# A change to a kernel

A Trainium2 kernel in raw Bass for eight cores. Each change is traced through the code before it is run; then its result is given, and at the end why.

## The inputs

From the reference program:

~~~python
D_MODEL = 1024
BATCH = 32
SEQ = 2048
DEPTH = 2
N_MIXERS = 2
N_MEM = 256
HG_HEADS = 8
HG_DK = D_MODEL // HG_HEADS
HG_DV = D_MODEL // HG_HEADS
D_MIX = HG_HEADS * HG_DV
HG_CHUNK = 16
CONV_WIDTH = 3
XA_HEADS = 4
XA_DH = 128
D_XA = XA_HEADS * XA_DH
D_IN = 4 * D_MIX + D_XA
D_CAT = D_MIX + D_XA
N_HGRN = (DEPTH + 1) // 2
N_CONV = DEPTH // 2
DN_ALPHA = (2 * DEPTH) ** 0.25
DN_BETA = (8 * DEPTH) ** -0.25
LN_EPS = 1e-5
RMS_EPS = 1e-5
kernel_name = "hgrn2_shortconv_memxattn_deepnorm_hybrid"
def setup_inputs(seed: int = 0) -> dict:
    key = jax.random.key(seed)
    ks = jax.random.split(key, 14)
    f32 = jnp.float32
    x = jax.random.normal(ks[0], (BATCH, SEQ, D_MODEL), f32)
    mem = jax.random.normal(ks[1], (BATCH, N_MEM, D_MODEL), f32)
    w_in = jax.random.normal(ks[2], (DEPTH, D_MODEL, D_IN), f32) * D_MODEL ** -0.5
    w_out = jax.random.normal(ks[3], (DEPTH, D_CAT, D_MODEL), f32) * (D_CAT ** -0.5 * DN_BETA)
    ln_g = 1.0 + 0.02 * jax.random.normal(ks[4], (DEPTH, D_MODEL), f32)
    ln_b = 0.02 * jax.random.normal(ks[5], (DEPTH, D_MODEL), f32)
    hgrn_lb_logits = 0.1 * jax.random.normal(ks[6], (N_HGRN + 1, D_MIX), f32)
    hgrn_norm_w = 1.0 + 0.02 * jax.random.normal(ks[7], (N_HGRN, HG_DV), f32)
    conv_w = jax.random.normal(ks[8], (N_CONV, CONV_WIDTH, D_MIX), f32) * CONV_WIDTH ** -0.5
    mem_ln_g = 1.0 + 0.02 * jax.random.normal(ks[9], (D_MODEL,), f32)
    mem_ln_b = 0.02 * jax.random.normal(ks[10], (D_MODEL,), f32)
    w_mem_kv = jax.random.normal(ks[11], (D_MODEL, 2 * D_XA), f32) * D_MODEL ** -0.5
    return {"x": x, "mem": mem, "w_in": w_in, "w_out": w_out, "ln_g": ln_g, "ln_b": ln_b,
            "hgrn_lb_logits": hgrn_lb_logits, "hgrn_norm_w": hgrn_norm_w, "conv_w": conv_w,
            "mem_ln_g": mem_ln_g, "mem_ln_b": mem_ln_b, "w_mem_kv": w_mem_kv}
~~~

## The kernel

This version passes the check below. Parts that the changes do not touch are left out, as marked.

~~~python
import numpy as np
from contextlib import ExitStack
import concourse.bass as bass
import concourse.mybir as mybir
from concourse.bass_utils import run_bass_kernel_spmd
F32 = mybir.dt.float32
BF16 = mybir.dt.bfloat16
AF = mybir.ActivationFunctionType
ALU = mybir.AluOpType
AX = mybir.AxisListType
D = 1024
DIN = 4608
# ... lines 13 to 20 left out
NRING = 12
NXR = 3
# ... lines 23 to 28 left out
class Queue:
    def __init__(self, eng):
        self.eng = eng
        self.met = {}
    def wait_ge(self, sem, value):
        if value > self.met.get(sem.name, 0):
            self.eng.wait_ge(sem, value)
            self.met[sem.name] = value
# ... lines 37 to 46 left out
SEMS = (
# ... lines 48 to 50 left out
    + ["cast_dve", "cast_act", "cast_pool"]
# ... lines 52 to 54 left out
    + ["lng0", "lng1", "lngm", "lbsub", "param", "lbl", "lbsig", "lbp", "ones", "cmask", "mhalf", "rmseps", "tmpf", "identf", "ident"]
    + ["lf", "en", "ed", "dgx", "scan", "rho", "dsub", "dgd", "carry", "ktb", "qtb", "k_tr", "ub", "state", "sq", "rs", "rg",
# ... lines 57 to 59 left out
class Kernel:
# ... lines 61 to 67 left out
    def sb(self, es, name, shape, dt):
        return es.enter_context(self.nc.sbuf_tensor(name, list(shape), dt))
    def ps(self, es, name, shape, dt):
        return es.enter_context(self.nc.psum_tensor(name, list(shape), dt))
    def schedule(self):
        nsb = self.nsb
        self.steps = 8 * nsb + 17
        self.mems, self.mem_at, self.tiles, self.tile_at, self.kv_at = [], {}, [], {}, {}
        for g in range(self.steps):
            i, s = divmod(g, 8)
            l, sb = (0, i) if s >= 4 else (1, i - 2)
            if 0 <= sb < nsb:
                self.mem_at[g] = len(self.mems)
                self.mems.append((g, l, sb, s % 4))
            l, sb, tt = (1, i - 3, 3) if s == 0 else (0, i - 1, s - 1) if s < 5 else (1, i - 2, s - 5)
            if 0 <= sb < nsb:
                self.tile_at[g] = len(self.tiles)
                self.tiles.append((g, l, sb, tt))
# ... lines 86 to 90 left out
        self.job_at = {g: j for j, (g, kind, n) in enumerate(self.jobs)}
        self.job_of = {(kind, n): j for j, (g, kind, n) in enumerate(self.jobs)}
        self.bf_no = {}
        for j, (g, kind, n) in enumerate(self.jobs):
            if kind == 0 or self.tiles[n][1] == 0:
                self.bf_no[j] = len(self.bf_no)
        for q in range(self.nseq):
            self.kv_at[8 * self.nsub * q - 2 if q else 3] = q
        self.parts = []
        for g in range(self.steps):
            self.parts += [(g, key) for key in self.parts_of(g)]
        self.first = {}
        for n, (g, key) in enumerate(self.parts):
# ... lines 104 to 107 left out
    def number_loads(self):
        self.part_value, self.back_value = {}, {}
        loads, backs = [0] * NRING, [0] * NRING
        for n, (g, key) in enumerate(self.parts):
# ... lines 112 to 118 left out
    def plan_staging(self):
        start = {}
        for n, (g, key) in enumerate(self.parts):
            start.setdefault(g, n)
        plan = []
        for key, n in self.first.items():
            g = self.parts[n][0]
            late = 0
            if n >= NRING:
                gp = self.parts[n - NRING][0]
                front = (gp in range(8 * self.nsb)) * 3 + (gp >= 1) + (gp in self.mem_at)
                late = int(gp == g - 1 and n - NRING - start[gp] >= front)
            plan.append((g - 1, late, 0, n, "part"))
        for i in range(12):
            plan.append((7 + i // 6, 1, 1, i, "wo0"))
            plan.append((16 + i // 3, 1, 1, i, "wo1"))
        plan.sort()
        first = [p for p in plan if p[0] < 0]
# ... lines 137 to 143 stand in the diff
        for f, (g, late, order, n, kind) in enumerate(plan):
# ... lines 145 to 154 stand in the diff
            uses[slot] += 1
            self.items.append((kind, n, eng, counts[eng], slot, 16 * uses[slot], last[slot]))
            last[slot] = f
            self.cast_at.setdefault((g, late), []).append(f)
        self.cast_total = counts
    def parts_of(self, g):
        keys = []
        u, ub, uc = self.head(g), self.head(g - 1), self.group(g)
        if u is not None:
            keys += [(0, u % 8, 1), (0, u % 8, 0)]
        if ub is not None:
            keys += [(0, ub % 8, 3)]
        if g in self.mem_at:
            _, l, sb, h = self.mems[self.mem_at[g]]
            keys += [(l, 8, h)]
        if u is not None:
# ... lines 171 to 174 left out
            keys += [(2, 0, i) for i in range(8)]
        return keys
    def head(self, g):
        return g if 0 <= g < 8 * self.nsb else None
    def group(self, g):
        return g - 13 if 0 <= g - 13 < 8 * self.nsb else None
    def cat_row(self, l, sb, r):
        if r < 3:
            return 15 * l + 2 * r + sb % 2, sb - 2
        return 15 * l + r + 3, sb - 1
def io_tensors(k):
    nc, nt = k.nc, k.nseq * k.slen
    k.x_d = nc.dram_tensor("x", [nt, D], F32, kind="ExternalInput").ap()
    k.mem_d = nc.dram_tensor("mem", [k.nseq * NMEM, D], F32, kind="ExternalInput").ap()
    k.win_d = nc.dram_tensor("w_in", [2, 9, 4, 128, 1024], F32, kind="ExternalInput").ap()
# ... lines 190 to 198 stand in the diff
    k.y_d = nc.dram_tensor("y", [nt, D], F32, kind="ExternalOutput").ap()
    k.winB = nc.dram_tensor("winB", [2, 9, 4, 128, 1024], BF16, kind="Internal").ap()
    k.woutB = nc.dram_tensor("woutB", [2, 4, 128, 3072], BF16, kind="Internal").ap()
    k.wkvB = nc.dram_tensor("wkvB", [8, 128, 1024], BF16, kind="Internal").ap()
    k.memn_d = nc.dram_tensor("memn", [k.nseq * NMEM, D], BF16, kind="Internal").ap()
    k.x1_d = nc.dram_tensor("x1", [nt, D], F32, kind="Internal").ap()
def tiles(k, es):
    k.ones = k.sb(es, "ones", [128, 128], BF16)
    k.cmask = k.sb(es, "cmask", [128, 128], F32)
    k.lng = [k.sb(es, f"lng{l}", [128, D], F32) for l in range(2)]
    k.lnb = [k.sb(es, f"lnb{l}", [128, D], F32) for l in range(2)]
    k.lbp = k.sb(es, "lbp", [128, 3, 8], F32)
    k.convw = k.sb(es, "convw", [128, 3, 8], F32)
    k.small = k.sb(es, "small", [128, 3], F32)
    k.normw, k.mhalf, k.rmseps = k.small[:, 0:1], k.small[:, 1:2], k.small[:, 2:3]
# ... lines 214 to 221 left out
    k.xr = [k.sb(es, f"xr{i}", [128, D], F32) for i in range(NXR)]
    k.xsb = [k.sb(es, f"xsb{i}", [128, D], BF16) for i in range(2)]
    k.xbb = [k.sb(es, f"xbb{i}", [128, D], BF16) for i in range(2)]
# ... lines 225 to 239 left out
    k.lbl = k.sg[:, 0:16].rearrange("p (r h) -> p r h", r=2)
# ... lines 241 to 258 left out
    k.bank["D"] = k.pS[:, 0, :]
# ... lines 260 to 262 left out
    k.stage = [k.perm[0][:], k.perm[1][:], k.KV[:, 1, :].bitcast(F32), k.memT[:].rearrange("p k t -> p (k t)").bitcast(F32),
# ... lines 264 to 272 left out
    g, kind, n = k.jobs[job]
    return k.tiles[n] if kind == 1 else None
def bf_gone(k, job):
    x = k.bf_no[job]
# ... lines 277 to 281 left out
def cast_target(k, kind, n, slot):
# ... lines 283 to 286 left out
    if kind == "wo0":
        return wo_piece(k, n)
    return k.stage[slot].bitcast(BF16)[:, 0:1024]
def wait_cast(k, q, f):
    kind, n, eng, value, slot, arrived, before = k.items[f]
# ... lines 292 to 300 left out
def tensor_program(k, pe):
    T, S, F = k.nc.tensor, k.sem, k.fills
# ... lines 303 to 308 left out
    def next_part(b, name):
        n = part_no[0]
        part_no[0] += 1
        k.part_fill.append((b, name))
        if n in k.item_of_part:
            kind, _, eng, value = k.items[k.item_of_part[n]][:4]
            pe.wait_ge(S["cast_" + eng], value)
# ... lines 316 to 324 left out
    def hgrn_scores(u):
        pe.wait_ge(S["ktb"], u + 1)
        pe.wait_ge(S["qtb"], u + 1)
        p = open_bank("D", ("sc", u))
# ... lines 329 to 339 left out
    def x_transpose(tt):
        b = "EFGH"[tt]
        p = open_bank(b, ("xt", tt)).bitcast(BF16).rearrange("p (k t) -> p k t", k=8)
        kind, _, eng, value = k.items[tt + (tt > 0)][:4]
        pe.wait_ge(S["cast_" + eng], value)
# ... lines 345 to 358 left out
    def hgrn_v(u, xT):
        w = next_part("A", ("v", u))
        p = open_bank("A", ("v", u))
# ... lines 362 to 365 left out
    def hgrn_o(u):
        p = open_bank("G", ("o", u))
        pe.wait_ge(S["drained_D"], F["sc", u])
        pe.wait_ge(S["ub"], u + 1)
# ... lines 370 to 377 left out
    def hgrn_ss(u):
        p = open_bank("F", ("ss", u))
        pe.wait_ge(S["sq"], u + 1)
        T.matmul(p, lhsT=k.ones[:], rhs=k.sqb[:], start=True, stop=True).then_inc(S["full_F"], 1)
    def mem_scores(m):
# ... lines 383 to 387 left out
        for half, b in enumerate("DE"):
            p = open_bank(b, ("s", m, half))
            for t in range(2):
                ts = slice((2 * half + t) * 128, (2 * half + t + 1) * 128)
# ... lines 392 to 399 left out
        for mc in range(2):
            mm = T.matmul(p, lhsT=mem_values(k, q)[:, mc, h * 128:(h + 1) * 128], rhs=PT[:, mc], start=(mc == 0), stop=(mc == 1))
        mm.then_inc(S["full_H"], 1)
    def out_half(n, half):
        g, l, sb, tt = k.tiles[n]
        b = "BC"[half]
        p = open_bank(b, ("y", l, sb, tt, half))
        pe.wait_ge(S["drained_H"], F["pv", k.mem_no[l, sb, 3]])
        if l == 0:
            pe.wait_ge(S["drained_G"], F["o", 8 * sb + 7])
        else:
            pe.wait_ge(S["cat1"], 8 * sb + 8)
        loads = sum(1 for i in range(1, n + 1) if k.tiles[i][1] != k.tiles[i - 1][1])
        for j in range(12):
            if j % 6 == 0:
# ... lines 415 to 421 stand in the diff
    def keys_values(q):
        pe.wait_ge(S["mem_tr"], 16 * (q + 1))
        for i in range(8):
            b = "HE"[i % 2]
            w = next_part(b, ("kv", q, i))
            p = open_bank(b, ("kv", q, i))
            if i < 4:
                for kc in range(8):
                    mm = T.matmul(p[:, 0:256], lhsT=w[:, kc, :], rhs=k.memT[:, kc, :], start=(kc == 0), stop=(kc == 7))
            else:
                for mc in range(2):
                    for kc in range(8):
                        mm = T.matmul(p[:, mc * 128:(mc + 1) * 128], lhsT=k.memT[:, kc, mc * 128:(mc + 1) * 128], rhs=w[:, kc, :], start=(kc == 0), stop=(kc == 7))
            mm.then_inc(S["full_" + b], 1)
    pe.wait_ge(S["ones"], 1)
# ... lines 437 to 441 left out
    for g in range(k.steps):
        u, ub, uc = k.head(g), k.head(g - 1), k.group(g)
        m, mb, n = k.mem_at.get(g), k.mem_at.get(g - 1), k.tile_at.get(g)
        if u is not None:
# ... lines 446 to 450 left out
            project("A", ("zf", u), xT)
            project("B", ("zq", u), xT)
        if ub is not None and ub < KEYS_PE:
            key_transpose(ub)
        if ub is not None:
            project("C", ("zg", ub), k.xTa[ub // 8 % 2])
            hgrn_scores(ub)
            hgrn_states(ub)
        if m is not None:
            l, sb = k.mems[m][1:3]
            if l == 1:
                for sem, value in rows_there(k, sb):
                    pe.wait_ge(sem, value)
            project("F", ("q", m), (k.xTa, k.xTb)[l][sb % 2])
        if u is not None:
            hgrn_v(u, xT)
        if n is not None:
            out_half(n, 0)
        if ub is not None:
            hgrn_o(ub)
        if m is not None:
# ... lines 472 to 478 stand in the diff
        if uc is not None:
            sb = uc // 8
# ... lines 481 to 486 stand in the diff
        if g in k.kv_at:
            keys_values(k.kv_at[g])
# ... lines 489 to 498 stand in the diff
        A.activation(out=k.thf[:], in_=bank["A"], func=AF.Tanh, scale=0.5).then_inc(S["drained_A"], 1)
    def query(u):
        act.wait_ge(S["qtb"], u)
        act.wait_ge(S["full_B"], F["zq", u])
        A.activation(out=k.qf[:], in_=bank["B"], func=AF.Silu).then_inc(S["drained_B"], 1)
    def gate(u):
        if u >= 1:
            act.wait_ge(S["drained_G"], F["o", u - 1])
        act.wait_ge(S["full_C"], F["zg", u])
        A.activation(out=k.gf[:], in_=bank["C"], func=AF.Silu).then_inc(S["drained_C"], 1)
    def log_forget(u):
        h = u % 8
        act.wait_ge(S["qtb"], u)
        act.wait_ge(S["drained_A"], F["zf", u])
        A.activation(out=k.lf[:], in_=k.thf[:], func=AF.Ln, scale=k.lbp[:, 0, h:h + 1], bias=k.lbp[:, 1, h:h + 1]).then_inc(S["lf"], 1)
    def values(u):
# ... lines 515 to 517 left out
        A.copy(out=k.vb[u % 2][:], in_=bank["A"]).then_inc(S["drained_A"], 1)
    def decays(u):
        act.wait_ge(S["ktb"], u)
        act.wait_ge(S["dsub"], u + 1)
        A.activation(out=k.En[:], in_=k.lf[:], func=AF.Exp, scale=-1.0).then_inc(S["en"], 1)
        act.wait_ge(S["en"], u + 1)
        A.activation(out=k.lf[:], in_=k.lf[:], func=AF.Exp).then_inc(S["ed"], 1)
        act.wait_ge(S["dgd"], u + 1)
        A.activation(out=k.dg[u % 2][:, 4:8], in_=k.dg[u % 2][:, 0:4], func=AF.Exp).then_inc(S["dgx"], 1)
    def squares(u):
# ... lines 528 to 530 left out
        A.activation(out=k.sqb[:], in_=bank["G"], func=AF.Square).then_inc(S["sq"], 1)
    def rms(u):
        act.wait_ge(S["rg"], u)
        act.wait_ge(S["full_F"], F["ss", u])
        A.activation(out=k.rs[:], in_=bank["F"], func=AF.Ln, scale=1.0 / 128.0, bias=k.rmseps).then_inc(S["drained_F"], 1)
        act.wait_ge(S["drained_F"], F["ss", u])
        A.activation(out=k.rs[:], in_=k.rs[:], func=AF.Exp, scale=-0.5).then_inc(S["rs"], 1)
    def mem_query(m):
# ... lines 539 to 541 left out
        A.activation(out=k.qx[:], in_=bank["F"], func=AF.Copy, scale=XA_SCALE).then_inc(S["drained_F"], 1)
    def mem_exp(m):
# ... lines 544 to 546 left out
        for t in range(4):
            b = "DE"[t // 2]
            e = A.activation(out=k.P[:, t, :], in_=bank[b][:, t % 2 * 256:(t % 2 + 1) * 256], func=AF.Exp, bias=k.nmax[:, t:t + 1], accum_out=k.xsum[:, t:t + 1])
            if t % 2 == 1:
                e.then_inc(S["drained_" + b], 1)
    def mem_row(m):
# ... lines 553 to 557 left out
        A.copy(out=out, in_=bank["H"]).then_inc(S["drained_H"], 1)
    def conv_b(uc):
# ... lines 560 to 562 left out
        A.copy(out=k.bcp[:], in_=bank["A"]).then_inc(S["drained_A"], 1)
    def conv_tap2(uc):
# ... lines 565 to 567 left out
        A.activation(out=k.cv[:], in_=k.ubuf[:, 2:ST + 2], func=AF.Copy, scale=k.convw[:, 2, c:c + 1]).then_inc(S["cv0"], 1)
    def conv_gate(uc):
        act.wait_ge(S["cat1"], uc)
        act.wait_ge(S["full_C"], F["zs", uc])
        A.activation(out=k.sg[:], in_=bank["C"], func=AF.Silu).then_inc(S["drained_C"], 1)
    def bf_rows(job):
        x = k.bf_no[job]
        if x >= 2:
            act.wait_ge(S[f"bf_gone{x % 2}"], 16 * (x // 2))
        act.wait_ge(S["lnout"], job + 1)
        A.copy(out=k.xbb[x % 2][:], in_=k.xr[job % NXR][:]).then_inc(S["xbb"], 1)
    def keys_values(q):
        if q == 1:
            act.wait_ge(S["cast_pool"], k.cast_total["pool"])
# ... lines 582 to 586 left out
        for i in range(8):
            b = "HE"[i % 2]
            act.wait_ge(S["full_" + b], F["kv", q, i])
            if i < 4:
                A.copy(out=mem_keys(k, q, i), in_=bank[b][:, 0:256]).then_inc(S["drained_" + b], 1)
            else:
                h = i - 4
                A.copy(out=mem_values(k, q)[:, :, h * 128:(h + 1) * 128], in_=bank[b][:, 0:256].rearrange("p (m j) -> p m j", m=2)).then_inc(S["drained_" + b], 1)
    def casts(g, late):
        for f in k.cast_at.get((g, late), ()):
            kind, n, eng, value, slot = k.items[f][:5]
            if eng == "act":
                wait_cast(k, act, f)
                A.copy(out=cast_target(k, kind, n, slot), in_=k.stage[slot]).then_inc(S["cast_act"], 1)
    def x_columns(tt):
        b = "EFGH"[tt]
        act.wait_ge(S["full_" + b], F["xt", tt])
        A.copy(out=k.xTa[0][:, :, tt * 128:(tt + 1) * 128], in_=bank[b].bitcast(BF16).rearrange("p (k t) -> p k t", k=8)).then_inc(S["drained_" + b], 1)
    casts(-1, 0)
    x_columns(1)
    x_columns(3)
    act.wait_ge(S["lbsub"], 1)
    A.activation(out=k.lbp[:, 2, :], in_=k.lbp[:, 2, :], func=AF.Tanh, scale=0.5).then_inc(S["lbsig"], 1)
    act.wait_ge(S["lbp"], 3)
    act.wait_ge(S["rmseps"], 1)
# ... lines 612 to 618 stand in the diff
        if ub is not None:
            gate(ub)
        if u is not None or ub is not None or m is not None:
# ... lines 622 to 633 stand in the diff
            mem_exp(m)
        if ub is not None:
            rms(ub)
        if mb is not None:
# ... lines 638 to 645 stand in the diff
            A.preload_act_table_set(TABLE_SILU)
        if uc is not None:
# ... lines 648 to 654 stand in the diff
    onesb = k.ones[:, 0:1].to_broadcast([128, ST])
    def mask_scores(u):
        if u >= 1:
            dve.wait_ge(S["full_G"], F["o", u - 1])
        dve.wait_ge(S["full_D"], F["sc", u])
        V.tensor_tensor(out=k.Ab[:].rearrange("p (c t) -> p c t", c=4), in0=bank["D"].rearrange("p (c t) -> p c t", c=4),
                        in1=k.cmask[:].unsqueeze(1).to_broadcast([128, 4, 128]), op=ALU.mult).then_inc(S["drained_D"], 1)
    def states(u):
        h, dg, W = u % 8, k.dg[u % 2], k.W[u % 8]
        fresh = u // 8 % k.nsub == 0
        dve.wait_ge(S["dgx"], u + 1)
        if u >= 1:
            dve.wait_ge(S["full_G"], F["o", u - 1])
        if u >= 8:
            dve.wait_ge(S["drained_E"], F["ds", u - 8])
        for c in range(4):
# ... lines 671 to 678 left out
            if c == 3:
                ops.then_inc(S["ub"], 1)
            dve.wait_ge(S["full_E"], F["ds", u])
            V.scalar_tensor_tensor(out=W[:], in0=W[:], scalar=dg[:, 4 + c:5 + c], in1=bank["E"][:, cs], op0=ALU.mult, op1=ALU.add).then_inc(S["state" if c < 3 else "drained_E"], 1)
    def scan(u):
# ... lines 684 to 687 left out
        V.tensor_tensor_scan(out=k.Bt[:], data0=onesb, data1=k.lf[:], initial=0.0, op0=ALU.mult, op1=ALU.add).then_inc(S["scan"], 1)
# ... lines 689 to 696 left out
    def keys(u):
# ... lines 698 to 705 left out
        V.scalar_tensor_tensor(out=k.ktb[:], in0=k.thf[:], scalar=-1.0, in1=k.En[:], op0=ALU.add, op1=ALU.mult).then_inc(S["ktb"], 1)
# ... lines 707 to 721 left out
    def residual(job, half):
        g, l, sb, tt = tile_of(k, job)
        b, xr = "BC"[half], k.xr[job % NXR]
        hs = slice(half * 512, (half + 1) * 512)
        dve.wait_ge(S[f"res_in{job % NXR}"], 16 * (job // NXR + 1))
        dve.wait_ge(S["full_" + b], F["y", l, sb, tt, half])
        V.scalar_tensor_tensor(out=xr[:, hs], in0=xr[:, hs], scalar=ALPHA, in1=bank[b], op0=ALU.mult, op1=ALU.add).then_inc(S["drained_" + b], 1)
    def ln_stats(job, half):
# ... lines 730 to 732 left out
        else:
            g, l, sb, tt = t
            b = "BC"[half]
            dve.wait_ge(S["drained_" + b], F["y", l, sb, tt, half])
        V.bn_stats(out=k.lnst[job % 2][:, half, :], in_=k.xr[job % NXR][:, half * 512:(half + 1) * 512]).then_inc(S["lnst"], 1)
# ... lines 738 to 744 left out
    def ln_center(job):
# ... lines 746 to 749 left out
        V.tensor_scalar(out=mv[:, 1:2], in0=mv[:, 1:2], scalar1=LN_EPS, scalar2=None, op0=ALU.add).then_inc(S["lneps"], 1)
        gam = ln_params(job)[0]
        V.scalar_tensor_tensor(out=xr[:], in0=xr[:], scalar=mv[:, 0:1], in1=gam[:], op0=ALU.subtract, op1=ALU.mult).then_inc(S["lnc"], 1)
    def ln_out(job):
# ... lines 754 to 757 left out
        V.scalar_tensor_tensor(out=xr[:], in0=xr[:], scalar=mv[:, 2:3], in1=bet[:], op0=ALU.mult, op1=ALU.add).then_inc(S["lnout"], 1)
    def hgrn_out(u):
# ... lines 760 to 764 left out
        V.scalar_tensor_tensor(out=out, in0=bank["G"], scalar=k.normw, in1=k.gf[:], op0=ALU.mult, op1=ALU.mult).then_inc(S["drained_G"], 1)
# ... lines 766 to 772 left out
    def conv_taps(uc):
# ... lines 774 to 776 left out
        V.scalar_tensor_tensor(out=k.cv[:], in0=k.ubuf[:, 1:ST + 1], scalar=k.convw[:, 1, c:c + 1], in1=k.cv[:], op0=ALU.mult, op1=ALU.add).then_inc(S["cv1"], 1)
        dve.wait_ge(S["cv1"], uc + 1)
        V.scalar_tensor_tensor(out=k.cv[:], in0=k.ubuf[:, 0:ST], scalar=k.convw[:, 0, c:c + 1], in1=k.cv[:], op0=ALU.mult, op1=ALU.add).then_inc(S["cv2"], 1)
    def conv_out(uc):
# ... lines 781 to 783 left out
        V.tensor_tensor(out=k.sg[:], in0=bank["D"], in1=k.sg[:], op=ALU.mult).then_inc(S["drained_D"], 1)
# ... lines 785 to 789 left out
    def casts(g, late):
        for f in k.cast_at.get((g, late), ()):
            kind, n, eng, value, slot = k.items[f][:5]
            if eng == "dve":
                wait_cast(k, dve, f)
                V.tensor_copy(cast_target(k, kind, n, slot), k.stage[slot]).then_inc(S["cast_dve"], 1)
# ... lines 796 to 804 left out
    casts(-1, 0)
    x_columns(0)
    x_columns(2)
    dve.wait_ge(S["lbl"], 16)
    V.tensor_tensor(out=k.lbp[:, 2, :], in0=k.lbl[:, 0, :], in1=k.lbl[:, 1, :], op=ALU.subtract).then_inc(S["lbsub"], 1)
    dve.wait_ge(S["lbsig"], 1)
    V.tensor_scalar(out=k.lbp[:, 0, :], in0=k.lbp[:, 2, :], scalar1=-0.25, scalar2=0.25, op0=ALU.mult, op1=ALU.add).then_inc(S["lbp"], 1)
    dve.wait_ge(S["lbp"], 1)
    V.tensor_scalar(out=k.lbp[:, 1, :], in0=k.lbp[:, 0, :], scalar1=-1.0, scalar2=1.0, op0=ALU.mult, op1=ALU.add).then_inc(S["lbp"], 1)
    V.tensor_scalar(out=k.lbp[:, 2, :], in0=k.lbp[:, 0, :], scalar1=-1.0, scalar2=None, op0=ALU.mult).then_inc(S["lbp"], 1)
    dve.wait_ge(S["lbp"], 3)
    dve.wait_ge(S["ones"], 1)
    dve.wait_ge(S["cmask"], 1)
    dve.wait_ge(S["param"], 32)
    for g in range(k.steps):
        u, ub, uc = k.head(g), k.head(g - 1), k.group(g)
        m, job = k.mem_at.get(g), k.job_at.get(g)
        tile = job is not None and tile_of(k, job) is not None
        if ub is not None and ub < KEYS_PE:
            key_columns(ub)
        if ub is not None:
            mask_scores(ub)
            states(ub)
# ... lines 828 to 834 stand in the diff
            residual(job, 0)
        if job is not None:
            ln_stats(job, 0)
        if tile:
            residual(job, 1)
        if job is not None:
            ln_stats(job, 1)
        if m is not None:
            mem_recip(m)
        if job is not None:
            ln_center(job)
            ln_out(job)
        if ub is not None:
            hgrn_out(ub)
        if uc is not None:
# ... lines 850 to 856 stand in the diff
        n = 4 * (sb - 1) + tt
        if n < 2:
            b = "EFGH"[tt]
            pool.wait_ge(S["full_" + b], F["xt", tt])
        pool.wait_ge(S[f"x_tr{tt % 2}"], 16 * (n // 2))
        P.dma_start(out=k.xsb[tt % 2][:], in_=k.x_d[sb * ST + tt * 128:sb * ST + (tt + 1) * 128, :]).then_inc(S[f"x_in{tt % 2}"], 16)
    def halo_in(uc):
        pool.wait_ge(S["cv2"], uc)
        if uc // 8 % k.nsub == 0:
            P.memset(k.ubuf[:, 0:2], 0.0).then_inc(S["halo_in"], 1)
        else:
            pool.wait_ge(S["halo_out"], uc - 7)
            P.tensor_copy(k.ubuf[:, 0:2], k.halo[:, uc % 8, :]).then_inc(S["halo_in"], 1)
    def halo_out(uc):
        pool.wait_ge(S["drained_B"], F["zc", uc])
# ... lines 872 to 875 left out
        P.tensor_tensor(out=mv[:, 2:3], in0=mv[:, 1:2], in1=k.mhalf, op=ALU.pow).then_inc(S["lnrstd"], 1)
    def rms_gate(u):
        pool.wait_ge(S["drained_C"], F["zg", u])
        pool.wait_ge(S["rs"], u + 1)
        P.tensor_tensor(out=k.gf[:], in0=k.gf[:], in1=k.rs[:], op=ALU.mult).then_inc(S["rg"], 1)
    def mem_norm(m):
        pool.wait_ge(S["xrec"], m + 1)
        for t in range(4):
            e = P.tensor_scalar(out=k.P[:, t, :], in0=k.P[:, t, :], scalar1=k.xrec[:, t:t + 1], scalar2=1.0, op0=ALU.mult, op1=ALU.mult)
        e.then_inc(S["pn"], 1)
    def store(job):
        t = tile_of(k, job)
        if t is None:
            return
        g, l, sb, tt = t
# ... lines 891 to 898 stand in the diff
                P.tensor_copy(cast_target(k, kind, n, slot), k.stage[slot]).then_inc(S["cast_pool"], 1)
    P.memset(k.tmpf, 1.0).then_inc(S["tmpf"], 1)
    pool.wait_ge(S["tmpf"], 1)
    P.affine_select(out=k.cv[:, 0:128], in_=k.tmpf, pattern=[[-1, 128]], compare_op=ALU.is_equal, fill=0.0, base=0, channel_multiplier=1).then_inc(S["identf"], 1)
    pool.wait_ge(S["identf"], 1)
    P.tensor_copy(k.ident[:], k.cv[:, 0:128]).then_inc(S["ident"], 1)
    P.affine_select(out=k.cmask[:], in_=k.tmpf, pattern=[[1, 128]], compare_op=ALU.is_ge, fill=0.0, base=0, channel_multiplier=-1).then_inc(S["cmask"], 1)
    P.memset(k.rmseps, RMS_EPS).then_inc(S["rmseps"], 1)
    P.memset(k.mhalf, -0.5).then_inc(S["mhalf"], 1)
# ... lines 908 to 916 stand in the diff
            halo_in(uc)
        if job is not None:
            rstd(job)
        if ub is not None:
            rms_gate(ub)
        if m is not None:
            mem_norm(m)
        if job is not None:
# ... lines 925 to 931 stand in the diff
def sync_program(k, sp):
    Y, S, F = k.nc.sync, k.sem, k.fills
    def load_part(n):
        if n >= len(k.parts) or n in k.item_of_part:
            return
        l, c, a = key = k.parts[n][1]
        first = k.first[key]
        b, name = k.part_fill[n - NRING]
        sp.wait_ge(S["full_" + b], F[name])
        if n - NRING in k.back_value:
            sp.wait_ge(S[f"back{n % NRING}"], k.back_value[n - NRING])
        sp.wait_ge(S[f"back{first % NRING}"], k.back_value[first])
        src = k.wkvB[a, :, :] if l == 2 else k.winB[l, c, a, :, :]
# ... lines 945 to 950 stand in the diff
            if before is not None and before not in handled:
                return
            if before is not None and k.items[before][0] == "wo1":
                sp.wait_ge(S[f"st_back{slot}"], 16 * (1 + sum(1 for i in k.items[:before] if i[0] == "wo1" and i[4] == slot)))
            if slot == 3 and before is None:
                if 0 not in passes:
                    return
                sp.wait_ge(S["full_H"], F["kv", 0, 6])
                sp.wait_ge(S["full_E"], F["kv", 0, 7])
            if kind == "x":
                src = k.x_d[n * 128:(n + 1) * 128, :]
            elif kind == "part":
                l, c, a = k.parts[n][1]
                src = k.wkv_d[a, :, :] if l == 2 else k.win_d[l, c, a, :, :]
            else:
                src = k.wout_d[0 if kind == "wo0" else 1, n // 3, :, n % 3 * 1024:(n % 3 + 1) * 1024]
# ... lines 967 to 972 stand in the diff
            if kind == "part":
                l, c, a = k.parts[n][1]
                dst = k.wkvB[a, :, :] if l == 2 else k.winB[l, c, a, :, :]
# ... lines 976 to 982 stand in the diff
        g, pl, sb, tt = k.tiles[after]
        sp.wait_ge(S["full_" + b], F["y", pl, sb, tt, q // 2])
        sp.wait_ge(S[f"wo_back{q}"], 16)
        if l == 1:
            for slot in range(4):
                sp.wait_ge(S[f"st_back{slot}"], 16 * sum(1 for i in k.items if i[0] == "wo1" and i[4] == slot))
        Y.dma_start(out=k.wo[q][:].rearrange("p k j -> p (k j)"), in_=k.woutB[l, q, :, :]).then_inc(S[f"wo{q}"], 16)
    def x_transpose(sb, tt):
        n = 4 * (sb - 1) + tt
        if sb >= 2:
            sp.wait_ge(S["full_F"], F["q", k.mem_no[0, sb - 2, 3]])
            sp.wait_ge(S["full_C"], F["zg", 8 * (sb - 2) + 7])
        sp.wait_ge(S[f"x_in{tt % 2}"], 16 * (n // 2 + 1))
        Y.dma_start_transpose(out=k.xTa[sb % 2][:, :, tt * 128:(tt + 1) * 128], in_=k.xsb[tt % 2][:]).then_inc(S[f"x_tr{tt % 2}"], 16)
    def key_transpose(u):
        if u >= 1:
            sp.wait_ge(S["full_E"], F["ds", u - 1])
        sp.wait_ge(S["ktb"], u + 1)
        if u == KEYS_PE:
            sp.wait_ge(S["drained_H"], F["kt", u - 1])
        Y.dma_start_transpose(out=k.ktok[:], in_=k.ktb[:]).then_inc(S["k_tr"], 16)
    def p_transpose(m):
        if m >= 1:
            sp.wait_ge(S["full_H"], F["pv", m - 1])
        sp.wait_ge(S["pn"], m + 1)
        Y.dma_start_transpose(out=k.PT[:], in_=k.P[:].rearrange("p t j -> p (t j)")).then_inc(S["p_tr"], 16)
    def load_rows(job):
        t = tile_of(k, job)
        if job >= NXR:
            before = job - NXR
            bt = tile_of(k, before)
            if before in k.bf_no:
                sp.wait_ge(S["xbb"], k.bf_no[before] + 1)
            if bt is not None:
                sp.wait_ge(S[f"res_out{before % NXR}"], 16 * stores_before(k, before))
# ... lines 1018 to 1020 left out
        else:
            g, l, sb, tt = t
            if l == 1:
                done = k.job_of[1, k.tile_no[0, sb, tt]]
                sp.wait_ge(S[f"res_out{done % NXR}"], 16 * stores_before(k, done))
            src = (k.x_d, k.x1_d)[l][sb * ST + tt * 128:sb * ST + (tt + 1) * 128, :]
        Y.dma_start(out=k.xr[job % NXR][:], in_=src).then_inc(S[f"res_in{job % NXR}"], 16)
    def rows_away(job):
        x = k.bf_no[job]
        t = tile_of(k, job)
        sp.wait_ge(S["xbb"], x + 1)
        if t is None:
            i = k.jobs[job][2]
            Y.dma_start(out=k.memn_d[i * 128:(i + 1) * 128, :], in_=k.xbb[x % 2][:]).then_inc(S[f"bf_gone{x % 2}"], 16)
            return
        g, l, sb, tt = t
        if sb >= 2:
            last = 8 * (sb - 2) + 7
            sp.wait_ge(S["full_D"], F["za", last])
            sp.wait_ge(S["full_F"], F["q", k.mem_no[1, sb - 2, 3]])
        Y.dma_start_transpose(out=k.xTb[sb % 2][:, :, tt * 128:(tt + 1) * 128], in_=k.xbb[x % 2][:]).then_inc(S[f"bf_gone{x % 2}"], 16)
    def mem_transpose(q):
        if q >= 1:
            sp.wait_ge(S["full_H"], F["kv", q - 1, 6])
            sp.wait_ge(S["full_E"], F["kv", q - 1, 7])
        for i in range(2):
            sp.wait_ge(*bf_gone(k, k.job_of[0, 2 * q + i]))
        Y.dma_start_transpose(out=k.memT[:], in_=k.memn_d[q * NMEM:(q + 1) * NMEM, :]).then_inc(S["mem_tr"], 16)
    passes = set()
    stage()
    load_rows(0)
    Y.dma_start(out=k.lng[1][:], in_=k.mg_d[0:1, :].partition_broadcast(128)).then_inc(S["lngm"], 16)
    Y.dma_start(out=k.lnb[1][:], in_=k.mb_d[0:1, :].partition_broadcast(128)).then_inc(S["lngm"], 16)
    write_back(-1, 0)
    reloaded = [NRING]
    last_mem = MEM_STEPS[2 * k.nseq - 1]
    def loads(count):
        for _ in range(count):
            load_part(reloaded[0])
# ... lines 1060 to 1066 stand in the diff
        loads((m is not None) + (u is not None))
# ... lines 1068 to 1074 stand in the diff
            for q in range(2, 4):
                load_wo(k.tiles[n + 1][1], q, n)
        if g + 1 in k.job_at:
            load_rows(k.job_at[g + 1])
        loads(2 * (uc is not None))
        if m is not None:
            p_transpose(m)
        loads(2 * (uc is not None))
# ... lines 1083 to 1098 stand in the diff
            Y.dma_start(out=k.lng[1][:], in_=k.lng_d[1:2, :].partition_broadcast(128)).then_inc(S["lng1"], 16)
            Y.dma_start(out=k.lnb[1][:], in_=k.lnb_d[1:2, :].partition_broadcast(128)).then_inc(S["lng1"], 16)
def build(nseq, slen):
    nc = bass.Bass("TRN2", target_bir_lowering=False)
    with ExitStack() as es:
        k = Kernel(nc, es, nseq, slen)
        pe, act, dve, pool, sp = (Queue(e) for e in (nc.tensor, nc.scalar, nc.vector, nc.gpsimd, nc.sync))
        io_tensors(k)
        tiles(k, es)
        tensor_program(k, pe)
        scalar_program(k, act)
        vector_program(k, dve)
        pool_program(k, pool)
        sync_program(k, sp)
    return nc
_NC_CACHE = {}
def _layout_w_in(w):
    wk = w.reshape(2, 8, 128, DIN)
    mix = wk[..., :4096].reshape(2, 8, 128, 4, 8, 128)
    mix = mix.transpose(0, 4, 3, 2, 1, 5)
    xa = wk[..., 4096:].reshape(2, 8, 128, 4, 128).transpose(0, 3, 2, 1, 4)[:, None]
    out = np.concatenate([mix, xa], axis=1)
    return np.ascontiguousarray(out.reshape(2, 9, 4, 128, 1024))
def _layout_w_out(w):
    wk = w.reshape(2, 12, 128, 2, 512)[:, list(ROWS)]
    wk = wk.reshape(2, 2, 6, 128, 2, 512).transpose(0, 4, 1, 3, 2, 5)
    return np.ascontiguousarray(wk.reshape(2, 4, 128, 3072))
def _layout_w_kv(w):
    wk = w.reshape(8, 128, 8, 128).transpose(2, 1, 0, 3)
    return np.ascontiguousarray(wk.reshape(8, 128, 1024))
def kernel(**inputs):
    x = np.ascontiguousarray(np.asarray(inputs["x"], dtype=np.float32))
    mem = np.ascontiguousarray(np.asarray(inputs["mem"], dtype=np.float32))
    Bt, S, _ = x.shape
    nseq = Bt // NCORES
    key = (nseq, S)
    if key not in _NC_CACHE:
        _NC_CACHE[key] = build(nseq, S)
    nc = _NC_CACHE[key]
    shared = {
        "w_in": _layout_w_in(np.asarray(inputs["w_in"], dtype=np.float32)),
# ... lines 1140 to 1148 stand in the diff
    }
    in_maps = []
    for c in range(NCORES):
        m = dict(shared)
        m["x"] = x[c * nseq:(c + 1) * nseq].reshape(nseq * S, D)
        m["mem"] = mem[c * nseq:(c + 1) * nseq].reshape(nseq * NMEM, D)
        in_maps.append(m)
    res = run_bass_kernel_spmd(nc, in_maps, core_ids=list(range(NCORES)))
    out = np.concatenate([r["y"].reshape(nseq, S, D) for r in res.results], axis=0)
    return out.astype(np.float32)
~~~

## The check

Each version is built for the chip and then run in the instruction-level simulator with its race detector on. The run must end, and the outputs must be finite and agree with the reference within bounds. A version can fail by a data race, a semaphore race, a deadlock, NaN or inf, wrong values, a read of memory that it has not written, or a refusal by the build. The simulator fills memory that was never written with NaN and refuses most reads of bytes that still belong to an earlier tile.

## Change 1, to the kernel above

~~~diff
--- before.py
+++ after.py
@@ -137,7 +137,7 @@
         rest = [p for p in plan if p[0] >= 0]
         xs = [(-1, 0, 0, tt, "x") for tt in range(4)]
         plan = [xs[0], first[0]] + xs[1:] + first[1:] + rest
-        self.items, self.cast_at, self.item_of_part = [], {}, {}
+        self.items, self.cast_at, self.item_of_part, self.item_of_wo = [], {}, {}, {}
         counts = {"dve": 0, "act": 0, "pool": 0}
         last = [None] * NSTAGE
         uses = [0] * NSTAGE
@@ -145,10 +145,11 @@
             if kind == "x":
                 eng = "act" if n % 2 else "dve"
             elif kind == "part":
-                eng = "act" if self.parts[n][1][0] == 1 or f % 2 else "dve"
+                eng = "pool"
                 self.item_of_part[n] = f
             else:
                 eng = "pool"
+                self.item_of_wo[kind, n] = f
             counts[eng] += 1
             slots = (0, 1, 2, 4, 5, 6, 7) if g < 7 else (0, 1, 2, 3, 6, 7) if g < 16 else (0, 1, 2, 3)
             slot = min(slots, key=lambda i: -1 if last[i] is None else last[i])
@@ -190,9 +191,9 @@
     k.wout_d = nc.dram_tensor("w_out", [2, 4, 128, 3072], F32, kind="ExternalInput").ap()
     k.lng_d = nc.dram_tensor("ln_g", [2, D], F32, kind="ExternalInput").ap()
     k.lnb_d = nc.dram_tensor("ln_b", [2, D], F32, kind="ExternalInput").ap()
-    k.lbl_d = nc.dram_tensor("hgrn_lb_logits", [2, D], F32, kind="ExternalInput").ap()
-    k.nw_d = nc.dram_tensor("hgrn_norm_w", [1, 128], F32, kind="ExternalInput").ap()
-    k.cw_d = nc.dram_tensor("conv_w", [1, 3, D], F32, kind="ExternalInput").ap()
+    k.lbl_d = nc.dram_tensor("hgrn_lb_logits", [128, 2, 8], F32, kind="ExternalInput").ap()
+    k.nw_d = nc.dram_tensor("hgrn_norm_w", [128, 1], F32, kind="ExternalInput").ap()
+    k.cw_d = nc.dram_tensor("conv_w", [128, 3, 8], F32, kind="ExternalInput").ap()
     k.mg_d = nc.dram_tensor("mem_ln_g", [1, D], F32, kind="ExternalInput").ap()
     k.mb_d = nc.dram_tensor("mem_ln_b", [1, D], F32, kind="ExternalInput").ap()
     k.wkv_d = nc.dram_tensor("w_mem_kv", [8, 128, 1024], F32, kind="ExternalInput").ap()
@@ -415,7 +416,7 @@
                 if loads:
                     pe.wait_ge(S[f"wo{2 * half + j // 6}"], 16 * loads)
                 else:
-                    pe.wait_ge(S["cast_pool"], 6 * half + 3 * (j // 6) + 3)
+                    pe.wait_ge(S["cast_pool"], k.items[k.item_of_wo["wo0", 6 * half + 3 * (j // 6) + 2]][3])
             row = k.cat_row(l, sb, ROWS[j])[0]
             mm = T.matmul(p, lhsT=k.cat[:, row, tt * 128:(tt + 1) * 128], rhs=k.wo[2 * half + j // 6][:, j % 6, :], start=(j == 0), stop=(j == 11))
         mm.then_inc(S["full_" + b], 1)
@@ -472,7 +473,8 @@
             mem_scores(m)
         if n is not None:
             out_half(n, 1)
-        if ub is not None:
+        late = n is None and uc is not None
+        if ub is not None and not late:
             hgrn_ss(ub)
         if mb is not None:
             mem_read(mb)
@@ -481,6 +483,8 @@
             for sem, value in rows_there(k, sb):
                 pe.wait_ge(sem, value)
             project("A", ("zb", uc), k.xTb[sb % 2])
+            if ub is not None and late:
+                hgrn_ss(ub)
             project("B", ("zc", uc), k.xTb[sb % 2])
             project("C", ("zs", uc), k.xTb[sb % 2])
             project("D", ("za", uc), k.xTb[sb % 2])
@@ -489,10 +493,10 @@
 def scalar_program(k, act):
     A, S, F = k.nc.scalar, k.sem, k.fills
     bank = k.bank
-    with k.nc.allow_non_contiguous_dma(reason="tiny param gathers"):
-        A.dma_start(out=k.lbl, in_=k.lbl_d.rearrange("r (h p) -> p r h", p=128)).then_inc(S["lbl"], 16)
-        A.dma_start(out=k.convw[:], in_=k.cw_d[0].rearrange("w (c p) -> p w c", p=128)).then_inc(S["param"], 16)
-        A.dma_start(out=k.normw, in_=k.nw_d.rearrange("o p -> p o")).then_inc(S["param"], 16)
+    A.dma_start(out=k.lbl, in_=k.lbl_d[:, :, :]).then_inc(S["lbl"], 16)
+    A.dma_start(out=k.convw[:], in_=k.cw_d[:, :, :]).then_inc(S["param"], 16)
+    with k.nc.allow_non_contiguous_dma(reason="one value for each partition"):
+        A.dma_start(out=k.normw, in_=k.nw_d[:, :]).then_inc(S["param"], 16)
     def forget(u):
         act.wait_ge(S["ktb"], u)
         act.wait_ge(S["full_A"], F["zf", u])
@@ -612,7 +616,7 @@
     act.wait_ge(S["param"], 32)
     for g in range(k.steps):
         u, ub, uc = k.head(g), k.head(g - 1), k.group(g)
-        m, mb, job = k.mem_at.get(g), k.mem_at.get(g - 1), k.job_at.get(g)
+        m, mb, before = k.mem_at.get(g), k.mem_at.get(g - 1), k.job_at.get(g - 1)
         if u is not None:
             forget(u)
             query(u)
@@ -622,12 +626,13 @@
             A.preload_act_table_set(TABLE_LOG)
         if u is not None:
             log_forget(u)
+        if before in k.bf_no:
+            bf_rows(before)
         if m is not None:
             mem_query(m)
         if u is not None:
             values(u)
             decays(u)
-        casts(g, 0)
         if ub is not None:
             squares(ub)
         if m is not None:
@@ -638,8 +643,6 @@
             mem_row(mb)
         if uc is not None:
             conv_b(uc)
-        if job in k.bf_no:
-            bf_rows(job)
         if uc is not None:
             conv_tap2(uc)
         if uc is not None or k.head(g + 1) is not None:
@@ -648,7 +651,6 @@
             conv_gate(uc)
         if g in k.kv_at:
             keys_values(k.kv_at[g])
-        casts(g, 1)
 def vector_program(k, dve):
     V, S, F = k.nc.vector, k.sem, k.fills
     bank = k.bank
@@ -828,7 +830,6 @@
         if u is not None:
             scan(u)
             keys(u)
-        casts(g, 0)
         if m is not None:
             mem_max(m)
         if tile:
@@ -850,7 +851,6 @@
             conv_product(uc)
             conv_taps(uc)
             conv_out(uc)
-        casts(g, 1)
 def pool_program(k, pool):
     P, S, F = k.nc.gpsimd, k.sem, k.fills
     def load_x(sb, tt):
@@ -891,8 +891,8 @@
         pool.wait_ge(S["lnout"], job + 1)
         dst = (k.x1_d, k.y_d)[l]
         P.dma_start(out=dst[sb * ST + tt * 128:sb * ST + (tt + 1) * 128, :], in_=k.xr[job % NXR][:]).then_inc(S[f"res_out{job % NXR}"], 16)
-    def casts(g):
-        for f in k.cast_at.get((g, 1), ()):
+    def casts(g, late):
+        for f in k.cast_at.get((g, late), ()):
             kind, n, eng, value, slot = k.items[f][:5]
             if eng == "pool":
                 wait_cast(k, pool, f)
@@ -908,9 +908,12 @@
     P.memset(k.rho[:], 0.0)
     P.tensor_copy(k.ones[:], k.tmpf).then_inc(S["ones"], 1)
     pool.wait_ge(S["mhalf"], 1)
+    casts(-1, 0)
     for g in range(k.steps):
         u, ub, uc = k.head(g), k.head(g - 1), k.group(g)
         m, job = k.mem_at.get(g), k.job_at.get(g)
+        if g < 12:
+            casts(g, 0)
         if u is not None and 1 <= u % 8 <= 4 and u // 8 + 1 < k.nsb:
             load_x(u // 8 + 1, u % 8 - 1)
         if uc is not None:
@@ -925,7 +928,9 @@
             store(job)
         if uc is not None:
             halo_out(uc)
-        casts(g)
+        if g >= 12:
+            casts(g, 0)
+        casts(g, 1)
     for i in range(NXR):
         last = max(j for j in range(len(k.jobs)) if j % NXR == i)
         pool.wait_ge(S[f"res_out{i}"], 16 * stores_before(k, last))
@@ -945,6 +950,7 @@
         Y.dma_start(out=k.ring[n % NRING][:].rearrange("p k j -> p (k j)"), in_=src).then_inc(S[f"part{n % NRING}"], 16)
     staged = [0]
     handled = set()
+    leaving = set()
     def stage():
         while staged[0] < len(k.items):
             kind, n, eng, value, slot, arrived, before = k.items[staged[0]]
@@ -967,6 +973,9 @@
             Y.dma_start(out=k.stage[slot], in_=src).then_inc(S[f"st_in{slot}"], 16)
             staged[0] += 1
     def write_back(g, late):
+        handled.update(leaving)
+        leaving.clear()
+        stage()
         for f in k.cast_at.get((g, late), ()):
             kind, n, eng, value, slot = k.items[f][:5]
             sp.wait_ge(S["cast_" + eng], value)
@@ -976,7 +985,7 @@
                 Y.dma_start(out=dst, in_=k.ring[n % NRING][:].rearrange("p k j -> p (k j)")).then_inc(S[f"back{n % NRING}"], 16)
             if kind == "wo1":
                 Y.dma_start(out=k.woutB[1, n // 3, :, n % 3 * 1024:(n % 3 + 1) * 1024], in_=k.stage[slot].bitcast(BF16)[:, 0:1024]).then_inc(S[f"st_back{slot}"], 16)
-            handled.add(f)
+            (leaving if kind == "wo1" else handled).add(f)
             stage()
     def load_wo(l, q, after):
         b = "BC"[q // 2]
@@ -1060,7 +1069,9 @@
             reloaded[0] += 1
     for g in range(k.steps):
         u, ub, uc = k.head(g), k.head(g - 1), k.group(g)
-        m, n, job = k.mem_at.get(g), k.tile_at.get(g), k.job_at.get(g)
+        m, n, before = k.mem_at.get(g), k.tile_at.get(g), k.job_at.get(g - 1)
+        if g < 12:
+            write_back(g, 0)
         loads(2 * (u is not None) + (ub is not None))
         if u is not None and 2 <= u % 8 <= 5 and u // 8 + 1 < k.nsb:
             x_transpose(u // 8 + 1, u % 8 - 2)
@@ -1068,7 +1079,8 @@
         if n is not None and n + 1 < len(k.tiles) and k.tiles[n + 1][1] != k.tiles[n][1]:
             for q in range(2):
                 load_wo(k.tiles[n + 1][1], q, n)
-        write_back(g, 0)
+        if before in k.bf_no:
+            rows_away(before)
         if u is not None and u >= KEYS_PE:
             key_transpose(u)
         if n is not None and n + 1 < len(k.tiles) and k.tiles[n + 1][1] != k.tiles[n][1]:
@@ -1083,16 +1095,16 @@
         if g in k.kv_at:
             loads(8)
             passes.add(k.kv_at[g])
-        if job in k.bf_no:
-            rows_away(job)
         if g + 1 in k.kv_at:
             mem_transpose(k.kv_at[g + 1])
         if g == 1:
             Y.dma_start(out=k.lng[0][:], in_=k.lng_d[0:1, :].partition_broadcast(128)).then_inc(S["lng0"], 16)
             Y.dma_start(out=k.lnb[0][:], in_=k.lnb_d[0:1, :].partition_broadcast(128)).then_inc(S["lng0"], 16)
         if 12 <= g < 16:
-            sp.wait_ge(S["cast_pool"], 3 * (g - 12) + 3)
+            sp.wait_ge(S["cast_pool"], k.items[k.item_of_wo["wo0", 3 * (g - 12) + 2]][3])
             Y.dma_start(out=k.woutB[0, g - 12, :, :], in_=k.wo[g - 12][:].rearrange("p k j -> p (k j)")).then_inc(S[f"wo_back{g - 12}"], 16)
+        if g >= 12:
+            write_back(g, 0)
         write_back(g, 1)
         if g == last_mem + 1:
             sp.wait_ge(S["lnout"], k.job_at[last_mem] + 1)
@@ -1140,9 +1152,9 @@
         "w_out": _layout_w_out(np.asarray(inputs["w_out"], dtype=np.float32)),
         "ln_g": np.ascontiguousarray(np.asarray(inputs["ln_g"], dtype=np.float32)),
         "ln_b": np.ascontiguousarray(np.asarray(inputs["ln_b"], dtype=np.float32)),
-        "hgrn_lb_logits": np.ascontiguousarray(np.asarray(inputs["hgrn_lb_logits"], dtype=np.float32)),
-        "hgrn_norm_w": np.ascontiguousarray(np.asarray(inputs["hgrn_norm_w"], dtype=np.float32)),
-        "conv_w": np.ascontiguousarray(np.asarray(inputs["conv_w"], dtype=np.float32)),
+        "hgrn_lb_logits": np.ascontiguousarray(np.asarray(inputs["hgrn_lb_logits"], dtype=np.float32).reshape(2, 8, 128).transpose(2, 0, 1)),
+        "hgrn_norm_w": np.ascontiguousarray(np.asarray(inputs["hgrn_norm_w"], dtype=np.float32).reshape(128, 1)),
+        "conv_w": np.ascontiguousarray(np.asarray(inputs["conv_w"], dtype=np.float32).reshape(3, 8, 128).transpose(2, 0, 1)),
         "mem_ln_g": np.ascontiguousarray(np.asarray(inputs["mem_ln_g"], dtype=np.float32)).reshape(1, D),
         "mem_ln_b": np.ascontiguousarray(np.asarray(inputs["mem_ln_b"], dtype=np.float32)).reshape(1, D),
         "w_mem_kv": _layout_w_kv(np.asarray(inputs["w_mem_kv"], dtype=np.float32)),
~~~

### Trace

1. Hunks in order.
 - Plan: adds `item_of_wo`; every "part" cast moves from ACT/DVE to Pool, counted on `cast_pool`.
 - `io_tensors` and host arrays: `lbl_d` [128,2,8], `nw_d` [128,1], `cw_d` [128,3,8].
 - `out_half`: the `wo0` wait takes its value from the item table.
 - PE loop: `hgrn_ss` (bank F) moves behind `zb` (bank A) when `n is None and uc is not None`.
 - ACT: parameter DMAs lose their rearranges; `bf_rows(job)` becomes `bf_rows(before)` one step later; casts leave the loop. DVE: casts leave the loop.
 - Pool: `casts(g, late)`, with `casts(g, 0)` at the step's head for g < 12, else at its end, and `casts(g, 1)` always at its end.
 - SP: `leaving` set, `write_back(g, 0)` moved the same way, `rows_away(before)` one step later.

2. Parameters. `reshape(2, 8, 128).transpose(2, 0, 1)` puts element h*128+p of row r at [p,r,h], the place that `"r (h p) -> p r h"` read. `reshape(3, 8, 128).transpose(2, 0, 1)` does the same for `"w (c p) -> p w c"`, and [128,1] matches `normw`. The SBUF targets and the increments (lbl 16, param 32) are unchanged, so values agree.

3. Do cast numbers match Pool's order? Values are given in sorted plan order (g, late, order, n). Pool runs `casts(-1, 0)`, then (g,0), then (g,1) in each step, whichever end of the step (g,0) sits at. Parts with n < 12 have late 0, so (-1,1) is empty. Only Pool increments `cast_pool`. The `x` items count 1, 2 on each of ACT and DVE, and PE reads those values from `items`. The old constants 6*half+3*(j//6)+3 would now be wrong, but `k.items[k.item_of_wo["wo0", ...]][3]` replaces them both in PE and in SP's step 12 to 15 copy. No stale count is printed; `keys_values(1)` uses `cast_total["pool"]`, reached by step 19 against its use at 30.

4. Is the operand legal on Pool? `P.tensor_copy(cast_target(...), k.stage[slot])` reads fp32 and writes bf16, all SBUF; the `wo0` and `wo1` casts already take this form. The Trainium skill's GPSIMD page forbids only PSUM and lists `tensor_copy`. It also warns that successive Pool instructions do not synchronise the cores: each cast works partition by partition on DMA-written data, and its slot's arrival semaphore is the `arrived` value of the item. The body of `wait_cast` is left out; it takes the queue as an argument and is unchanged.

5. Can Pool block at a step's head for g < 12? A part cast at step g waits for the fill of part n-12. `late` is 1 when that part belongs to step g at or beyond `front`, so late 0 needs at most zf, zq, zg, q, v of step g. At step 2 the twelve parts of step 3 are n = 11..22 (parts per step 3, 4, 4); n = 22 replaces part 10, the `v` of step 2, at index 3 < front 4. PE reaches `hgrn_v(2)` using keys of head 1 and banks drained by steps 1 and 2 of ACT/DVE. Pool's step-2 `rstd`, `rms_gate` and `load_x` are not among these inputs. No cycle. SP, waiting on the same casts in `write_back(2, 0)`, also owes PE nothing before `v(2)`: the parts of step 2 are cast in step 1.

6. For g >= 12 the casts follow `halo_out`. Pool's step-g waits on lnout, rs, xrec and drained_B come from step g, and the parts are wanted at g+1. SP waits for them after its own step-g loads and transposes. At 12, the `zb`..`za` parts replace parts two or more steps old. No cycle.

7. Does `leaving` starve staging? From g = 16 there are four slots. Step 16: (16,0) holds q, zb, zc, zs; za replaces index 5 of step 16, which equals front, so it is late. (16,1) then holds za and three wo1, wo1 last by `order`. The next four items, (17,0), have those four slots as `before`. `write_back(17, 0)` begins with `handled.update(leaving)` and `stage()`, which waits `st_back` and loads the slots before the first `cast_pool` wait of that call. Within one call no item takes the slot of a wo1 of that call, so nothing waits on a slot kept back by its own call. The last wo1 are at (19,1); `load_wo` for layer 1 is at g = 20 and its `st_back` totals are already issued.

8. Ring races: PE waits the cast; a later `load_part(n)` waits `full_` of part n-12 and, where it was a first part, its `back`. First parts are written back in the step before their use, and their reload is issued steps later, so SP never waits on its own future DMA.

9. `hgrn_ss` behind `zb`. Tiles are absent with uc present at g = 13..16 only (g = 17 is tile (0,1,0); at 137..140 `ub` is None). At 13, PE waits `rows_there` for sb 0, whose last job is at step 12. That needs `bf_rows` on ACT at step 13, placed before `mem_query` and so before `rms(12)`, then SP `rows_away`, placed after loads that need only zf, zq, zg, q and v. PE has issued all those. Bank A needs `drained_A` from `values(13)`, also ahead of `rms` on ACT. Bank F still sees q before ss. `mem_read` ahead of ss needs the previous step's `p_transpose`. It closes.

10. Delayed rows in steady state. At s = 5, tile s = 4's rows are copied by ACT and sent by SP in the same step as the first `zb`. `lnout` comes from DVE's previous step. `load_wo` precedes `rows_away` on SP only at s = 4 and s = 0, where `zb` does not wait for the row being sent (at s = 0 the former job is layer 1). Reloading `xr` waits `xbb` of job-3, copied by then: for consecutive jobs, loaded at step g, that copy is at g-1. `xbb` is guarded by `bf_gone`.

11. Memory rows: `mem_transpose(0)` runs at step 2 and waits `bf_gone` of jobs 0 and 1. SP now sends a job's rows one step later, before `mem_transpose` in the step. A job 1 at step 1 is sent at step 2, in time; at step 2 it would be sent at 3, after SP's own wait, a hang. `load_rows(0)` before the loop puts job 0 at step 0. `MEM_STEPS` is left out, so job 1's step is not shown. Later passes (30 and on) have slack.

12. Stage areas lent to other buffers: `write_back` waits for every cast, x included, before `handled`, and SP stays the writer by DMA. Moving the casts to Pool leaves that wait in place. The aliases of slots 4 to 7 are left out.

13. Weighing: no fault follows from the printed lines. The riskiest accesses are PE's `zb` at step 13 ahead of `hgrn_ss`, for which `bf_rows(before)` stands ahead of `rms` on ACT, and the ring writes by Pool, which PE reads only behind `wait_ge(S["cast_" + eng], value)`. The one open point is job 1's step, whose failure would be a hang. The forecast is a pass.

Verdict before the run: it passes the check (chance of passing: 80 in 100).

### Result

The version passed the check. It also gave the right result on a Trainium2 chip.

## Why change 1 passed

A near version deadlocked:

~~~text
DeadlockException: Deadlock detected!
simulate(): machine quiescent with 5 timeline(s) still parked — deadlock:
  Core 0: ACT waits for PE, PE waits for SP, SP waits for PL, PL waits for ACT.
  Core 0: ACT is stuck at I-23830 (EventSemaphore, just before kernel.py:539): full_F (Sem105) is 19 and must be >= 20. PE I-1697 (Matmult, kernel.py:382) would add 1, but comes 12 instructions after I-1685, where PE is stuck; 237 more instructions would add to it.
[cut]
~~~

From that version to this one:

~~~diff
--- before.py
+++ after.py
@@ -951,5 +951,5 @@
     staged = [0]
     handled = set()
-    recent = []
+    leaving = set()
     def stage():
         while staged[0] < len(k.items):
@@ -974,4 +974,7 @@
             staged[0] += 1
     def write_back(g, late):
+        handled.update(leaving)
+        leaving.clear()
+        stage()
         for f in k.cast_at.get((g, late), ()):
             kind, n, eng, value, slot = k.items[f][:5]
@@ -983,9 +986,5 @@
             if kind == "wo1":
                 Y.dma_start(out=k.woutB[1, n // 3, :, n % 3 * 1024:(n % 3 + 1) * 1024], in_=k.stage[slot].bitcast(BF16)[:, 0:1024]).then_inc(S[f"st_back{slot}"], 16)
-            recent.append(f)
-            for r in list(recent):
-                if k.items[r][0] != "wo1" or len(recent) > 3:
-                    recent.remove(r)
-                    handled.add(r)
+            (leaving if kind == "wo1" else handled).add(f)
             stage()
     def load_wo(l, q, after):
@@ -1081,6 +1080,4 @@
             for q in range(2):
                 load_wo(k.tiles[n + 1][1], q, n)
-        if g >= 12:
-            write_back(g, 0)
         if before in k.bf_no:
             rows_away(before)
@@ -1107,4 +1104,6 @@
             sp.wait_ge(S["cast_pool"], k.items[k.item_of_wo["wo0", 3 * (g - 12) + 2]][3])
             Y.dma_start(out=k.woutB[0, g - 12, :, :], in_=k.wo[g - 12][:].rearrange("p k j -> p (k j)")).then_inc(S[f"wo_back{g - 12}"], 16)
+        if g >= 12:
+            write_back(g, 0)
         write_back(g, 1)
         if g == last_mem + 1:
~~~

The most delicate place is step 13. PE issues `project("A", ("zb", uc), ...)` ahead of `hgrn_ss(12)`. `zb` first waits on `rows_there`, and SP supplies those rows with `rows_away(before)`.

In the near version SP ran `if g >= 12: write_back(g, 0)` ahead of `rows_away(before)`. That call waits for `cast_pool`, and Pool runs `casts(g, 0)` only at the end of step 13, after `rms_gate(12)`. `rms_gate(12)` waits for `rs` from ACT's `rms(12)`, which waits for `full_F` from `hgrn_ss(12)`, which stands behind `zb`. This is the message's ring: ACT, PE, SP, Pool, ACT.

The count fits. Bank F has had one `xt`, `ss` 0 to 11 and `q` at steps 4 to 7, 12 and 13: 1 + 12 + 6 = 19. The missing 20th is `ss` of head 12. The message does not name PE's wait at I-1685, but it says that PE waits for SP. Of the waits in front of `zb`, only the one for the rows is SP's to meet: Pool casts the part, and ACT drains bank A.

Here `write_back(g, 0)` for g >= 12 comes late in SP's step, after `rows_away(before)`, so the rows leave without any Pool cast of that step. The `leaving` lines, which also differ, are not what mends this: the first `wo1` casts are at step 16, and until then both versions add each cast to `handled` at once. `bf_rows(before)` also stands ahead of `rms` on ACT. The rule comes from the code's queue order and the message: an in-order queue must not wait for a late product of the step before issuing something that product depends on.

The trace in hindsight. The forecast was right. Step 9 decided it, with step 6's remark that SP waits for the casts "after its own step-g loads and transposes"; the trace did not join the two into the ring the near version shows.

Step 6 is false in "the `zb`..`za` parts replace parts two or more steps old". By PE's order, step 12 uses five parts and step 13 nine, with `zb` to `za` at indices 5 to 8. Twelve parts back, `zs` and `za` replace `zf` and `zq` of step 12, the step in which they are cast. Both lie below `front` 5, so no cycle follows.

Step 11's open doubt rested on the left-out `MEM_STEPS`; the pass settles that no hang arises there. Step 4 left `wait_cast` unseen and step 12 the slot aliases; the simulator run reported no race.

To carry over. When a wait on another engine's casts is moved within an in-order queue's step, list what that queue issues after the wait, and check that the casting engine's earlier waits in the step do not depend on any of it.
